# A change to a kernel

A Trainium2 kernel in raw Bass. Each change is traced through the code before it is run; then its result is given, and at the end why.

## The inputs

From the reference program:

~~~python
D_MODEL = 1024
BATCH = 1
SEQ = 256
DEPTH = 2
HEAD_DIM = 64
EPS = 1e-6
SWA_Q_HEADS = 8
SWA_KV_HEADS = 2
SWA_GROUP = SWA_Q_HEADS // SWA_KV_HEADS
WINDOW = 128
BLOCK = 128
SWA_WIDTH = SWA_Q_HEADS * HEAD_DIM
KV_WIDTH = SWA_KV_HEADS * HEAD_DIM
SSM_WIDTH = D_MODEL // 2
SSM_GROUP_CH = 16
SSM_GROUPS = SSM_WIDTH // SSM_GROUP_CH
SSM_STATE = 64
DT_MIN = 0.001
DT_MAX = 0.1
EVEN_IN = SWA_WIDTH + 2 * KV_WIDTH + SSM_WIDTH
EVEN_MIX = SWA_WIDTH + SSM_WIDTH
SB_HEADS = D_MODEL // HEAD_DIM
SB_WIDTH = SB_HEADS * HEAD_DIM
SB_BLOCK = 128
D_FF = -(-8 * D_MODEL // (3 * 256)) * 256
N_EVEN = (DEPTH + 1) // 2
N_ODD = DEPTH // 2
DEPTH_2 = 1
GLA_HEADS = 4
GLA_DK = 64
GLA_DV = 128
GLA_LOWRANK = 16
GLA_TAU = 16.0
GLA_CHUNK = 64
MOBA_HEADS = 8
MOBA_DH = 64
MOBA_BLOCK = 256
MOBA_TOPK = 3
MOBA_QCHUNK = 128
REL_BUCKETS = 32
REL_MAX_DIST = 128
MEM_LEN = 256
MEM_HEADS = 4
MEM_DH = 128
N_GROUPS = 4
EXPERTS_PER_GROUP = 8
N_EXPERTS = N_GROUPS * EXPERTS_PER_GROUP
def setup_inputs(seed=0):
    out = dict(first_inputs(seed))
    for name, value in second_inputs(seed + 1).items():
        if name != "x":
            out[name + "_2"] = value
    return out
def setup_inputs(seed=0):
    import zlib
    import numpy as np
    out = dict(_drawn_inputs(seed))
    spreads = {}
    factors = {'even_norm': 3.682,
     'q_norm': 5.761,
     'k_norm': 8.0,
     'sinks': 4.31,
     'ssm_a_re': 56.502,
     'ssm_c_im': 2.692,
     'ssm_b_glu': 8.0,
     'odd_norm': 2.729,
     'g_mem_2': 8.0,
     'g_mix_2': 3.109,
     'b_alpha_2': 3.601,
     'g_gla_head_2': 3.69,
     'g_cross_2': 8.0,
     'b_router_group_2': 28.896,
     'b_router_expert_2': 57.288,
     'g_final_2': 8.057,
     'g_moe_2': 8.0,
     'w_router_group_2': 2.77,
     'w_router_expert_2': 2.835}
    for name, (base, spread) in spreads.items():
        noise = np.random.default_rng([zlib.crc32(name.encode()), seed]).standard_normal(out[name].shape)
        drawn = base * np.exp(spread * noise) if base else spread * noise
        out[name] = __import__('jax').numpy.asarray(drawn.astype(out[name].dtype))
    for name, factor in factors.items():
        out[name] = (out[name] * factor).astype(out[name].dtype)
    return out
~~~

## The kernel

This version passes the check below. Parts that the changes do not touch are left out, as marked.

~~~python
from contextlib import ExitStack
import math
import numpy as np
import concourse.bass as bass
from concourse import mybir
F32 = mybir.dt.float32
F32R = mybir.dt.float32r
I32 = mybir.dt.int32
U32 = mybir.dt.uint32
ALU = mybir.AluOpType
ACT = mybir.ActivationFunctionType
AX = mybir.AxisListType
P = 128
T = 256
# ... lines 15 to 22 left out
CHUNKS = T // CHUNK
D_FF = 2816
REL_BUCKETS, REL_MAX_DIST = 32, 128
GLA_HEADS, GLA_CHUNK, GLA_TAU = 4, 64, 16.0
MOBA_HEADS = 8
MEM_HEADS = 4
N_GROUPS, PER_GROUP, N_EXPERTS, D_EXPERT = 4, 8, 32, 512
OFF_QG, OFF_KG, OFF_VG, OFF_RG, OFF_ALR = 0, 256, 512, 1024, 1536
OFF_QM, OFF_KM, OFF_VM, OFF_ZG, OFF_ZM = 1552, 2064, 2576, 3088, 4112
SLABS = 12
RING = 6
HI_SLABS = 4
PIECE = 2048
UNIT = 256
FFN_UNITS = D_FF // UNIT
LOOP_UNITS = 4
LOOP_PIECES = 3 * LOOP_UNITS
SLOTS = 32
TEAM = P // SLOTS
TEAMS = N_EXPERTS // TEAM
TEAM_PIECES = TEAM * 6
EXTRA = 10
EXPERT_SLAB = (7, 2, 3, 6, 4, 5, 10, 11, 8, 0, 9, 1)
STREAM = [("u", 2), ("kv", 1), ("q", 2), ("glu", 1), ("even_out_b", 2), ("even_out_a", 2), ("ffn0", 3 * FFN_UNITS),
          ("odd_q0", 2), ("odd_k0", 2), ("odd_v0", 2), ("odd_q1", 2), ("odd_k1", 2), ("odd_v1", 2),
          ("odd_out", 4), ("ffn1", 3 * FFN_UNITS),
          ("g_q", 1), ("g_k", 1), ("g_v", 2), ("g_r", 2), ("m_q", 2), ("m_k", 2), ("m_v", 2),
          ("z", 8), ("proj_g", 2), ("proj_m", 2), ("mix_out", 4),
          ("mem_k", 2), ("c_q", 2), ("mem_v", 2), ("c_out", 2), ("moe", TEAMS * TEAM_PIECES)]
FIRST_PIECE = {}
_n = 0
for _name, _count in STREAM:
    FIRST_PIECE[_name] = _n
    _n += _count
SPLIT_NAMES = (["ffn0"] + [f"odd_{c}{half}" for half in range(2) for c in "qkv"]
               + ["odd_out", "ffn1", "g_q", "g_k", "g_v", "g_r", "m_q", "m_k", "m_v", "z", "proj_g", "proj_m", "mix_out",
                  "mem_k", "c_q", "mem_v", "c_out"])
SPLIT_TILES = ["swa_o", "sb0_o", "sb1_o", "moba_o", "g_oT", "c_o"]
SPLIT_PIECES = [FIRST_PIECE[name] + i for name in SPLIT_NAMES for i in range(dict(STREAM)[name])]
SPLIT_NO = {k: h for h, k in enumerate(SPLIT_PIECES)}
SPLIT_NORMS = (1, 2, 3, 4, 5, 6)
PAIR_BANKS = {("odd_q0", 0): 6, ("odd_q0", 1): 7, ("g_q", 0): 6, ("g_k", 0): 7, ("mem_k", 1): 7, ("c_q", 0): 5, ("c_q", 1): 6, ("router", 0): 5, ("router", 1): 6}
OUT_HI_SLABS = {SLABS - HI_SLABS + SPLIT_NO[FIRST_PIECE["c_out"] + i] % HI_SLABS: i for i in range(2)}
EXPERT_FREE = [None if slab == 7 else FIRST_PIECE["c_q"] + 2 if slab == 6 else
               FIRST_PIECE["c_out"] + OUT_HI_SLABS[slab] + 1 if slab in OUT_HI_SLABS else
               FIRST_PIECE["mem_v"] + 2 if slab >= 8 else
               max(k for k in range(FIRST_PIECE["moe"]) if k % RING == slab) + 1 for slab in EXPERT_SLAB]
VA = ["v", "a"]
ATTENTION = [("_s", ["v"] * 8), ("_pt", VA * 4), ("_o", ["v", "a"])]
def attention_tiles(name):
    return [(name + part, who) for part, who in ATTENTION]
TILE_PLAN = ([("cols", ["v"]), ("norm0", VA * 2), ("u", ["a"] * 2), ("ssm_c", ["v"] * 2), ("kv", ["a"]),
              ("ssm_w", ["a"] * 8), ("q", ["a"]), ("ssm_k", ["a"]), ("q", ["a"]), ("swa_qT", ["a"] * 2), ("swa_kT", ["a"]),
              ("swa_s", ["v"] * 8)]
             + [("glu", ["a"] * 2), ("swa_pt", VA * 4), ("swa_o", ["v"] * 2), ("norm1", ["v"] * 4), ("norm2", ["v"] * 4), ("odd_q0", ["v"] * 2), ("odd_k0", ["v"] * 2), ("sb0_s", ["v"] * 8), ("odd_v0", VA),
                ("odd_q1", ["v"] * 2), ("odd_k1", ["v"] * 2), ("sb0_pt", VA * 4), ("sb0_o", ["v"] * 2), ("sb1_s", ["v"] * 8), ("odd_v1", VA),
# ... lines 79 to 87 stand in the diff
                ("router", ["v"] * 2), ("rank", ["v"])])
TILE_NO, TILE_NAME, TILE_WHO, TILE_COUNT = {}, [], [], {}
for _name, _who in TILE_PLAN:
    for _w in _who:
        _i = TILE_COUNT.get(_name, 0)
        TILE_NO[(_name, _i)] = len(TILE_WHO)
        TILE_COUNT[_name] = _i + 1
        TILE_NAME.append((_name, _i))
        TILE_WHO.append(_w)
ROW_NORM = {0: 0, 1: 8, 2: 16, 3: 24, 4: 32, 6: 40, 7: 48, 5: 56}
ROW_LOADS, MISC_LOADS = 18, 9
RESIDUAL_NO = {"even_out": 0, "ffn0": 1, "odd_out": 2, "ffn1": 3, "mix_out": 4, "c_out": 5, "moe": 6}
ROW_D, ROW_BGLU, ROW_BALPHA, ROW_QN, ROW_KN, ROW_ARE, ROW_AIM, ROW_FINAL, ROWS = 64, 68, 72, 74, 75, 76, 92, 108, 116
ROW_MOE, COLS = ROWS, ROWS + KT
ROUTE_FILLERS = 22, 6
GLU_FILLERS = 56
FILLERS = {}
RAW_NORMS = (1, 2, 3, 4)
RESIDUALS_BEFORE = {1: 1, 2: 2, 3: 3, 4: 4, 6: 5, 7: 6, 8: 7}
def bucket_ranges():
    n = np.arange(T)
    exact = REL_BUCKETS // 2
    nf = np.maximum(n, 1).astype(np.float32)
    large = exact + (np.log(nf / exact) / math.log(REL_MAX_DIST / exact) * (REL_BUCKETS - exact)).astype(np.int32)
    b = np.where(n < exact, n, np.minimum(large, REL_BUCKETS - 1))
    return [(int(k), int(n[b == k].min()), int(n[b == k].max())) for k in np.unique(b)]
class Order:
    def __init__(self, engine, sem):
        self.engine, self.sem, self.count = engine, sem, 0
    def mark(self, instruction):
        self.count += 1
        instruction.then_inc(self.sem, 1)
        return self.count
    def done(self, instruction):
        self.engine.wait_ge(self.sem, self.mark(instruction))
def build(nc, a, out):
    with ExitStack() as ctx:
        def sb(name, shape, dt=F32):
            return ctx.enter_context(nc.sbuf_tensor(name, shape, dt))
        def sb_over(name, shape, first, floats):
            return nc.alloc_sbuf_tensor_at(name, shape, F32R, offset=first + 4 * floats)
        def next_byte():
            return -(-nc.sbuf_base // 32) * 32
        def sem(name):
            return ctx.enter_context(nc.semaphore(name))
        ring_byte = next_byte()
        ring = sb("ring", [P, SLABS, PIECE])
        X = sb("X", [P, 2, D])
        XN = sb("XN", [P, 2, D])
        HT_byte = next_byte()
        HT = sb("HT", [P, KT, T])
        MT_byte = next_byte()
        MT = sb("MT", [P, KT, T])
        ident = sb("ident", [P, P])
        cols = sb("cols", [P, COLS])
        fixed = sb("fixed", [P, 2304])
# ... lines 144 to 207 left out
        m_q, m_k, m_v = at(3072, 4, T), at(4096, 4, T), at(5120, 2, 512)
        g_la, g_b, g_d1, g_d2 = at(6144, 2, T), at(6656, 2, T), at(7168, 2, T), at(7680, 2, T)
        g_x = [at(8192 + 512 * i, 2, T) for i in range(4)]
        g_kl, g_att, g_st, g_o = at(10240, 2, T), at(10752, 2, 4, P), at(11776, 2, 3, P), at(12544, 2, 4, P)
        g_gain = at(13568, 512)
        alrT = at(14080, T)
        S2, PT2 = at(6144, 8, 384), at(9216, 8, 384)
        g_osq = at(14336, 2, 4, P)
        sig = [at(c, 2, T) for c in (15360, 15872, 0, 512, 1024, 1536, 2048, 2560)]
# ... lines 217 to 238 left out
        earlier, ones, slot_no = at(4736, P), at(4864, P), at(4992, TEAM, SLOTS)
# ... lines 240 to 246 left out
        BT = XN[:, :, :].rearrange("p a (h k) -> p (a h) k", k=T)
        ps = ctx.enter_context(nc.psum_tensor("ps", [P, 8, 512], F32))
# ... lines 249 to 258 left out
        bias_stored, bias_loaded = sem("bias_stored"), sem("bias_loaded")
# ... lines 260 to 288 left out
        scored, expd, probs = sem("scores_ready"), sem("exp_ready"), sem("probs_ready")
        gla_y, gla_l, gla_d, gla_e, gla_in = (sem("gla_gate_arg"), sem("gla_log"), sem("gla_decay_args"),
# ... lines 291 to 335 left out
        def wait_all_emptied(eng, name):
            n = TILE_COUNT[name]
            for i in range(max(0, n - 2), n):
                wait_emptied(eng, name, i)
        def over_teams(eng, first, team, lower=None, peel=False):
# ... lines 341 to 359 left out
        ATT = {"moba": 0, "c": 1}
        block = ctx.enter_context(nc.Block())
        @block.sync
        def _(sp):
# ... lines 364 to 497 left out
            for name, off, n in (("g_q", OFF_QG, 1), ("g_k", OFF_KG, 1), ("g_v", OFF_VG, 2), ("g_r", OFF_RG, 2),
                                 ("m_q", OFF_QM, 2), ("m_k", OFF_KM, 2), ("m_v", OFF_VM, 2), ("z", OFF_ZG, 8)):
# ... lines 500 to 513 left out
        def _(pool):
# ... lines 515 to 576 left out
            pool.dma_start(BT, bass.AP(bias_dram.tensor, offset=P - 1, ap=[[383, P], [P * 384, 8], [1, T]]))\
                .then_inc(bias_loaded, 16)
# ... lines 579 to 590 left out
        def _(act):
# ... lines 592 to 624 left out
            def softmax_exp(name, S, heads, spans, scale=1.0):
                act.wait_ge(scored, ATT[name] + 1)
                for k, (c0, c1) in enumerate(spans):
                    for h in range(heads):
                        i = k * heads + h
                        ins = act.activation(S[:, h, c0:c1], S[:, h, c0:c1], ACT.Exp, bias=sm[:, 16 + i:17 + i],
                                             scale=scale, accum_out=sm[:, 32 + i:33 + i])
                return ins
# ... lines 633 to 825 left out
                    act.activation(four(S1, part), four(S1, part), ACT.Exp).then_inc(sb_expd, 1)
                if half == 0:
                    piece_hi_part("odd_v1", 1)
                pt_odd(name, A1, 384)
                for i in range(2):
                    out_hi_part(name + "_o", i, 4 * half + 2 * i)
                if half == 0:
                    for n in (0, 1):
                        piece_hi_part("odd_out", n)
            for n in range(3):
                piece_hi_part("ffn1", n)
            norm_columns_split(3)
            norm_sq(3, X)
            piece_hi_part("ffn1", 3)
            glu(1)
            piece_hi_part("g_q", 0)
            piece_hi_part("g_k", 0)
            piece_hi_part("g_v", 0)
            norm_columns_split(4)
            norm_sq(4, X)
            act.wait_ge(normed, 10)
            def empty_scaled(name, i, dst):
                b = full_tile(act, name, i)
                for tb in range(2):
                    ins = act.activation(dst[:, tb, 256 * i:256 * i + 256], b[:, tb * 256:tb * 256 + 256], ACT.Copy,
                                         scale=ms[:, 26 + tb:27 + tb])
                ins.then_inc(emptied["a"], 1)
            piece_hi_part("g_v", 1)
            piece_hi_part("g_r", 0)
            piece_hi_part("g_r", 1)
            for name, dst, later in (("g_v", g_v, "m_q"), ("g_r", g_r, "m_k")):
                for i in range(2):
                    empty_scaled(name, i, dst)
                    piece_hi_part(later, i)
            wait_emptied(act, "g_r", 1)
            act.activation(at(14336, 2, 512), g_r, ACT.Sigmoid).then_inc(r_sig, 1)
            for later in ("m_v", "z"):
                for i in range(2):
                    piece_hi_part(later, i)
            for i in range(2):
                empty_scaled("m_v", i, m_v)
                piece_hi_part("z", 2 + i)
            act.wait_ge(gla_y, 1)
            o.done(act.activation(g_d1, g_la, ACT.Abs))
            o.done(act.activation(g_d1, g_d1, ACT.Exp, scale=-1.0))
            act.activation(g_d2, g_d1, ACT.Ln, bias=one[:, 0:1]).then_inc(gla_l, 1)
            act.wait_ge(gla_d, 1)
            act.activation(g_x[0], g_d1, ACT.Exp, scale=1.0 / GLA_TAU)
            act.activation(g_x[1], g_d1, ACT.Exp, scale=-1.0 / GLA_TAU)
            act.activation(g_x[2], g_d2, ACT.Exp, scale=1.0 / GLA_TAU)
            act.activation(ssm[:, 21, 0:8], g_b.rearrange("p a (n c) -> p (a n) c", c=GLA_CHUNK)[:, :, GLA_CHUNK - 1],
                           ACT.Exp, scale=1.0 / GLA_TAU)
            act.activation(g_x[3], g_b, ACT.Exp, scale=1.0 / GLA_TAU).then_inc(gla_e, 1)
            def gates(tiles):
                for i in tiles:
                    wait_emptied(act, "z", i)
# ... lines 882 to 895 stand in the diff
                out_hi_part("moba_o", i, 4 + 2 * i)
# ... lines 897 to 903 stand in the diff
            norm_sq(5, mem_raw)
            def merged_hi(i):
                act.wait_ge(summed, i + 1)
                act.activation(HT_hi[:, 2 * i:2 * i + 2, :], HT[:, 2 * i:2 * i + 2, :], ACT.Copy).then_inc(summed_hi, 1)
            piece_hi_part("mix_out", 0)
            piece_hi_part("mix_out", 1)
            merged_hi(0)
            merged_hi(1)
            piece_hi_part("mix_out", 2)
            merged_hi(2)
            merged_hi(3)
            piece_hi_part("mix_out", 3)
            piece_hi_part("mem_k", 0)
            norm_columns_split(5, HTm_hi)
            piece_hi_part("mem_k", 1)
            piece_hi_part("c_q", 0)
            norm_sq(6, X)
            piece_hi_part("c_q", 1)
            empty("mem_k", 1, c_k[:, 2:4, :], 2)
            norm_columns_split(6)
            for i in range(2):
                piece_hi_part("mem_v", i)
            empty("c_q", 1, c_q[:, 2:4, :], 2)
            piece_hi_part("c_out", 0)
            softmax_exp("c", S3, 4, ((0, T), (T, 2 * T)), scale=float(P) ** -0.5).then_inc(expd, 1)
            empty("mem_v", 1, c_v[:, :, 256:512], 2)
            pt_odd("c", PT3, 512, 4)
            piece_hi_part("c_out", 1)
            for i in range(2):
                out_hi_part("c_o", i, 2 * i)
            norm_sq(7, X)
            norm_columns(7)
            act.wait_ge(rt_root, 1)
            for tb in range(2):
                act.activation(XN[:, tb, :].rearrange("p (k c) -> p c k", k=KT),
                               X[:, tb, :].rearrange("p (c k) -> p c k", k=KT), ACT.Copy,
                               scale=ms[:, 32 + tb:33 + tb]).then_inc(normed, 1)
            act.wait_ge(rt_arg, 1)
            for tb in range(2):
                q = rt[:, 128 * tb:128 * tb + 128]
                act.activation(q[:, 88:92], q[:, 32:36], ACT.Exp, bias=q[:, 93:94], accum_out=q[:, 92:93])
                act.activation(q[:, 94:95], q[:, 120:121], ACT.Exp).then_inc(rt_exp, 1)
            def gathered(g):
                act.wait_ge(m_gathered, g * 2 + 1)
                for kt in range(4):
                    act.activation(mGT[:, kt, :], ps[:, 0, kt * P:(kt + 1) * P], ACT.Copy,
                                   scale=moe_gain[:, kt:kt + 1]).then_inc(m_gt["a"], 1)
            def turned(g):
                act.wait_ge(m_turned, g + 1)
                act.activation(mSWT, ps[:, 6, 0:T], ACT.Copy).then_inc(m_swt, 1)
            def first(g):
                gathered(g)
                turned(g)
            def team(g, it, look):
                act.wait_ge(m_gate, g + 1)
                act.activation(mE, ps[:, 2, :], ACT.Sigmoid).then_inc(m_sig, 1)
# ... lines 960 to 979 left out
        def _(pe):
# ... lines 981 to 1143 left out
            def feature_major_split(name, count, hi=HT_hi, lo=HT_lo, first=0, after=None):
                for i in range(first, first + count):
                    wh, wl = split_piece(FIRST_PIECE[name] + i, KT)
                    b = open_tile(pe, name, i)
                    if (name, i) in PAIR_BANKS:
                        pe.wait_ge(residual, 4 * RESIDUALS_BEFORE[6])
                    for f in range(2):
                        for kt in range(KT):
                            if after and i == first and f == kt % 2 == 0:
                                wait_emptied(pe, after, kt // 2)
                            c = slice(f * P, (f + 1) * P)
                            ins = three_passes(b[:, f * T:(f + 1) * T], (wh[:, kt, c], wl[:, kt, c]),
                                               (hi[:, kt, :], lo[:, kt, :]), kt == 0, kt == KT - 1)
                            if i > first and f == kt == 0:
                                ins.then_inc(piece_used, 1)
                    ins.then_inc(bank_full, 1)
                pe.wait_ge(bank_full, full_count(name, first + count - 1))
                pe.nop().then_inc(piece_used, 1)
# ... lines 1162 to 1222 left out
            def scores(name, q, k, heads=range(8)):
                for h in heads:
                    b = open_tile(pe, name + "_s", h)
                    pe.matmul(b[:, 0:T], q(h)[:, P:T], k(h)[:, 0:T], start=True, stop=True)
                    pe.matmul(b[:, T:384], q(h)[:, 0:P], k(h)[:, 0:P], start=True, stop=True).then_inc(bank_full, 1)
# ... lines 1228 to 1319 left out
            scores("swa", lambda h: swa_qT[64 * (h % 2):64 * (h % 2) + 64, h // 2, :],
# ... lines 1321 to 1323 left out
            pe.wait_ge(s_yT, 2)
            feature_major("glu", 1, uT, 4)
            for half in range(2):
                turn_probs("swa", S0, (swa_probs, half + 1), range(4 * half, 4 * half + 4))
            pe.wait_ge(s_mixin, 1)
            output_part("even_out_b", (0,), 2, 2, 1)
            weighted_values("swa", PT0, lambda h, kb: qkv[:, kb, 640 + 64 * (h // 4):704 + 64 * (h // 4)])
            pe.wait_ge(s_mixin, 2)
            even_lo_of = lambda kt: even_lo[:, kt if kt < 4 else kt - 2, :]
            output_part_split("even_out_b", (1,), 3, 2, 1, MT_hi, even_lo_of)
            wait_all_emptied(pe, "swa_o")
            output_part_split("even_out_a", range(2), 0, 2, 1, MT_hi, even_lo_of)
            norm(1, wait=False, closes="even_out")
            glu(0)
            norm(2, wait=False, closes="ffn0")
            feature_major_pair(2, (("odd_q0", 0), ("odd_q0", 1)))
            spread_roots(2)
            feature_major_split("odd_k0", 2)
            for half in range(2):
                name = f"sb{half}"
                wait_all_emptied(pe, f"odd_q{half}")
                wait_all_emptied(pe, f"odd_k{half}")
                scores(name, lambda h: oq[64 * (h % 2):64 * (h % 2) + 64, 4 * half + h // 2, :],
                       lambda h: ok[64 * (h % 2):64 * (h % 2) + 64, 4 * half + h // 2, :])
                token_major_split(f"odd_v{half}", 2)
                if half == 0:
                    feature_major_split("odd_q1", 2)
                    feature_major_split("odd_k1", 2)
                else:
                    output_part_split("odd_out", range(2), 0, 0, 3, MT_hi, odd_lo_of)
                for part in range(2):
                    turn_probs(name, S1, (sb_expd, 2 * half + part + 1), range(4 * part, 4 * part + 4))
                wait_all_emptied(pe, f"odd_v{half}")
                weighted_values(name, A1, lambda h, kb: ov[:, kb, 512 * half + 64 * h:512 * half + 64 * h + 64])
                if half == 0:
                    wait_all_emptied(pe, name + "_o")
            output_part_split("odd_out", range(2, 4), 2, 0, 3, MT_hi, odd_lo_of, tiles="sb1_o")
            norm(3, wait=False, closes="odd_out")
            glu(1)
            norm(4, wait=False, closes="ffn1")
            feature_major_pair(4, (("g_q", 0), ("g_k", 0)))
            spread_roots(4)
            token_major_split("g_v", 2)
            token_major_split("g_r", 2)
            b = open_tile(pe, "g_alr", 0)
            for part in (HT_hi, HT_lo):
                for kt in range(KT):
                    ins = pe.matmul(b[0:16, 0:T], alr_w[:, kt, :], part[:, kt, :].bitcast(F32),
                                    start=(part is HT_hi and kt == 0), stop=(part is HT_lo and kt == KT - 1))
            ins.then_inc(bank_full, 1)
            wait_emptied(pe, "g_alr", 0)
            b = open_tile(pe, "g_a", 0)
            for hp in range(2):
                ins = pe.matmul(b[:, hp * T:(hp + 1) * T], alpha_w[:, hp * P:(hp + 1) * P], alrT[0:16, :],
                                start=True, stop=True)
            ins.then_inc(bank_full, 1)
# ... lines 1380 to 1386 stand in the diff
                for hp in range(2):
                    ins = pe.transpose(b[:, tb * T + hp * P:tb * T + (hp + 1) * P], g_x[2][:, hp, tb * P:(tb + 1) * P],
                                       ident[:, :])
            ins.then_inc(bank_full, 1)
            for odd in range(2):
                b = open_tile(pe, "g_att", odd)
                r = slice(64 * odd, 64 * odd + 64)
                for tb in range(2):
                    for hp in range(2):
                        c = (2 * tb + hp) * P
                        ins = pe.matmul(b[:, c:c + P], g_x[1][r, hp, tb * P:(tb + 1) * P],
                                        g_x[0][r, hp, tb * P:(tb + 1) * P], start=True, stop=True)
                ins.then_inc(bank_full, 1)
            wait_emptied(pe, "g_kT", 0)
            for t, chunks in enumerate(((0, 2), (1,))):
                b = open_tile(pe, "g_kv", t)
                c0 = GLA_CHUNK * t
                for hp, n in ((hp, n) for hp in range(2) for n in chunks):
                    col = hp * 256 + (n // 2) * P
                    for hh in range(2):
                        h = 2 * hp + hh
                        ins = pe.matmul(b[64 * hh:64 * hh + 64, col:col + P],
                                        g_kl[c0:c0 + 64, n // 2, 64 * h:64 * h + 64],
# ... lines 1410 to 1415 stand in the diff
                b = open_tile(pe, "g_o", odd)
                for tb, hp in ((tb, hp) for tb in range(2) for hp in range(2)):
                    h, hh, c = 2 * hp + odd, 64 * odd, (2 * tb + hp) * P
                    pe.matmul(b[:, c:c + P], g_att[:, tb, h, :], g_v[:, tb, h * P:(h + 1) * P],
                              start=True, stop=False, skip_group_check=True)
                    for e in range(2):
                        n = 2 * tb + e
                        if n:
                            ins = pe.matmul(b[64 * e:64 * e + 64, c:c + P],
                                            g_x[3][hh:hh + 64, hp, 64 * n:64 * n + 64],
# ... lines 1426 to 1434 stand in the diff
            for i in range(2):
                b = open_tile(pe, "g_oT", i)
                for hh in range(2):
                    for tb in range(2):
                        ins = pe.transpose(b[:, hh * T + tb * P:hh * T + (tb + 1) * P], g_o[:, tb, 2 * i + hh, :],
                                           ident[:, :])
                ins.then_inc(bank_full, 1)
            feature_major_split("z", 2, first=6)
            wait_all_emptied(pe, "g_oT")
            projection_split("proj_g", MT_hi[:, 0:4, :], mixer_lo[:, 0:4, :])
            wait_all_emptied(pe, "moba_o")
            projection_split("proj_m", MT_hi[:, 4:8, :], mixer_lo[:, 4:8, :])
            output_part_split("mix_out", range(3), 0, 0, 3, HT_hi, lambda kt: HT_lo[:, kt, :], merged)
            norm(5, wait=False)
            output_part_split("mix_out", range(3, 4), 3, 0, 3, HT_hi, lambda kt: HT_lo[:, kt, :], merged)
            output_done("mix_out")
            feature_major_split("mem_k", 2, HTm_hi, HTm_lo, after="norm5")
            norm(6, wait=False)
            feature_major_pair(6, (("c_q", 0), ("c_q", 1)))
            wait_all_emptied(pe, "mem_k")
            for h in range(MEM_HEADS):
                wait_emptied(pe, "c_q", h // 2)
                b = open_tile(pe, "c_s", h)
                for tb in range(2):
                    ins = pe.matmul(b[:, tb * T:(tb + 1) * T], c_q[:, h, tb * P:(tb + 1) * P], c_k[:, h, :],
                                    start=True, stop=True)
                ins.then_inc(bank_full, 1)
            token_major_split("mem_v", 2, HTm_hi, HTm_lo)
            pe.wait_ge(probs, 2)
            for h in range(MEM_HEADS):
                b = open_tile(pe, "c_pt", h)
                for kb in range(2):
                    for tb in range(2):
                        ins = pe.transpose(b[:, kb * T + tb * P:kb * T + (tb + 1) * P],
                                           S3[:, h, tb * T + kb * P:tb * T + (kb + 1) * P], ident[:, :])
                ins.then_inc(bank_full, 1)
            wait_all_emptied(pe, "mem_v")
            for t in range(2):
                b = open_tile(pe, "c_o", t)
                for hh in range(2):
                    h = 2 * t + hh
                    wait_emptied(pe, "c_pt", h)
                    for kb in range(2):
                        ins = pe.matmul(b[:, hh * T:(hh + 1) * T], c_v[:, kb, h * P:(h + 1) * P],
                                        PT3[:, h, kb * T:(kb + 1) * T], start=(kb == 0), stop=(kb == 1))
                ins.then_inc(bank_full, 1)
            output_part_split("c_out", range(2), 0, 0, 1, MT_hi, lambda kt: c_lo[:, kt, :], tiles="c_o")
            norm(7, wait=False, closes="c_out")
            logits = [bank("router", tb)[:, 0:36] for tb in range(2)]
            for kt in range(KT):
                if kt % 2 == 0:
                    wait_emptied(pe, "norm7", kt // 2)
                for tb in range(2):
                    ins = pe.matmul(logits[tb], HT[:, kt, tb * P:(tb + 1) * P], router_w[:, kt, :],
                                    start=(kt == 0), stop=(kt == KT - 1))
                    if kt == KT - 1:
# ... lines 1491 to 1618 left out
        def _(ve):
# ... lines 1620 to 1676 left out
            def masked_scores(name, S, mask, heads=range(8)):
                for h in heads:
                    b = full_tile(ve, name + "_s", h)
                    parts = mask(h)
                    for c0, c1, m in parts:
                        ins = ve.tensor_tensor(S[:, h, c0:c1], b[:, c0:c1], m, ALU.add)
                    ins.then_inc(emptied["v"], 1)
                ve.wait_ge(emptied["v"], emptied_count(name + "_s", heads[-1])[1])
            def maxima(S, heads, spans, scale=1.0, sink=None):
                n = heads * len(spans)
                for k, (c0, c1) in enumerate(spans):
                    c = o.mark(ve.tensor_reduce(sm[:, k * heads:(k + 1) * heads], S[:, :, c0:c1], AX.X, ALU.max))
                ve.wait_ge(v_order, c)
                if sink is not None:
                    o.done(ve.tensor_tensor(sm[:, 0:n], sm[:, 0:n], sink, ALU.max))
                c = o.mark(ve.tensor_scalar(sm[:, 16:16 + n], sm[:, 0:n], -scale, None, ALU.mult))
                if sink is not None:
                    c = o.mark(ve.tensor_tensor(sm[:, 64:64 + n], sink, sm[:, 0:n], ALU.subtract))
                ve.wait_ge(v_order, c)
                ve.nop().then_inc(scored, 1)
            def normalise(S, heads, spans, count, sink=False):
                ve.wait_ge(expd, count)
                n = heads * len(spans)
                if sink:
                    o.done(ve.tensor_tensor(sm[:, 32:32 + n], sm[:, 32:32 + n], sm[:, 48:48 + n], ALU.add))
                o.done(ve.reciprocal(sm[:, 80:80 + n], sm[:, 32:32 + n]))
                for k, (c0, c1) in enumerate(spans):
                    r = sm[:, 80 + k * heads:80 + (k + 1) * heads].unsqueeze(2).to_broadcast([P, heads, c1 - c0])
                    ins = ve.tensor_tensor(S[:, :, c0:c1], S[:, :, c0:c1], r, ALU.mult)
                ins.then_inc(probs, 1)
# ... lines 1707 to 1719 left out
            def piece_lo_part(name, n, it=None):
                k = FIRST_PIECE[name] + n
                h = SPLIT_NO[k]
                ve.wait_ge(hi_made, h + 1 if it is None else it * LOOP_PIECES + (h + 1))
                ve.tensor_tensor(piece_lo[k % RING][:, :], ring[:, k % RING, :],
                                 piece_hi[:, h % HI_SLABS, :].bitcast(F32), ALU.subtract).then_inc(split, 1)
# ... lines 1726 to 1935 left out
            spans = ((0, T), (T, 384))
            by_half = lambda v, half: v.rearrange("p (k h) -> p k h", k=2)[:, :, 4 * half:4 * half + 4]
            def local_maxima(half):
                m, neg, gap, sink = (by_half(v, half) for v in (sm[:, 0:16], sm[:, 16:32], sm[:, 64:80], sinks[:, :]))
                for k, (c0, c1) in enumerate(spans):
# ... lines 1941 to 1947 left out
            def local_normalise(half):
# ... lines 1949 to 1952 left out
                for k, (c0, c1) in enumerate(spans):
                    S = S0[:, 4 * half:4 * half + 4, c0:c1]
# ... lines 1955 to 1960 left out
            masked_scores("swa", S0, local, range(4))
# ... lines 1962 to 1965 left out
            masked_scores("swa", S0, local, range(4, 8))
# ... lines 1967 to 2017 left out
            for half in range(2):
                name = f"sb{half}"
                for part in range(2):
                    masked_scores(name, S1, lambda h: [(0, 384, mask_sb[:, :])], range(4 * part, 4 * part + 4))
# ... lines 2022 to 2031 left out
                for part in range(2):
                    S, A, R = (flat(v[:, 4 * part:4 * part + 4, :]) for v in (S1, A1, R1))
# ... lines 2034 to 2060 left out
            piece_lo_part("g_q", 0)
            piece_lo_part("g_k", 0)
            add_residual(3)
            norm_columns_split(4)
            norm(4, X)
            def by_root(name, i, dst, scale=1.0):
                b = full_tile(ve, name, i).rearrange("p (a t) -> p a t", a=2)
                ve.scalar_tensor_tensor(dst, b, scale, roots[4][1].unsqueeze(1).to_broadcast([P, 2, T]), ALU.mult, ALU.mult)\
                    .then_inc(emptied["v"], 1)
            piece_lo_part("g_v", 0)
            keep_roots(4)
            by_root("g_q", 0, g_q, 0.125)
            piece_lo_part("g_v", 1)
            by_root("g_k", 0, g_k)
            o.mark(ve.memset(g_att, 0.0))
            for name in ("g_r", "m_q"):
                for i in range(2):
                    piece_lo_part(name, i)
            b = full_tile(ve, "g_alr", 0)
            ve.tensor_tensor(alrT[0:16, :], b[0:16, 0:T], roots[4][1][0:16, :], ALU.mult).then_inc(emptied["v"], 1)
            b = full_tile(ve, "g_a", 0)
            for hp in range(2):
                ins = ve.tensor_scalar(g_la[:, hp, :], b[:, hp * T:(hp + 1) * T],
                                       cols[:, ROW_BALPHA + hp:ROW_BALPHA + hp + 1], None, ALU.add)
            ins.then_inc(emptied["v"], 1)
            wait_emptied(ve, "g_a", 0)
            ve.nop().then_inc(gla_y, 1)
            for i in range(2):
                piece_lo_part("m_k", i)
            ve.wait_ge(r_sig, 1)
            re = at(14336, 2, 512)
            c = o.mark(ve.tensor_tensor(re, re, g_r, ALU.mult))
            for i in range(2):
                by_root("m_q", i, m_q[:, 2 * i:2 * i + 2, :], 0.125)
            for i in range(2):
                piece_lo_part("m_v", i)
            for i in range(2):
                by_root("m_k", i, m_k[:, 2 * i:2 * i + 2, :])
            for i in range(4):
                piece_lo_part("z", i)
            ve.wait_ge(gla_l, 1)
            fl = lambda v: v.rearrange("p a b -> p (a b)")
            o.done(ve.scalar_tensor_tensor(fl(g_la), fl(g_la), 0.0, fl(g_d2), ALU.min, ALU.subtract))
            for hp in range(2):
                c = o.mark(ve.tensor_tensor_scan(g_b[:, hp, :], scan_chunks[:, :], g_la[:, hp, :], 0.0,
                                                 ALU.mult, ALU.add))
            ve.wait_ge(v_order, c)
            ch = lambda v: v.rearrange("p a (n c) -> p (a n) c", c=GLA_CHUNK)
            mid = ch(g_b)[:, :, GLA_CHUNK // 2 - 1:GLA_CHUNK // 2].to_broadcast([P, 8, GLA_CHUNK])
            end = ch(g_b)[:, :, GLA_CHUNK - 1:GLA_CHUNK].to_broadcast([P, 8, GLA_CHUNK])
            ve.tensor_tensor(ch(g_d1), ch(g_b), mid, ALU.subtract)
            ve.tensor_tensor(ch(g_d2), end, ch(g_b), ALU.subtract).then_inc(gla_d, 1)
            for i in range(2):
                by_root("z", i, sig[i])
            ve.wait_ge(gla_e, 1)
            wait_emptied(ve, "g_k", 0)
# ... lines 2117 to 2122 stand in the diff
                b = full_tile(ve, "g_att", odd)
                for tb, hp in ((tb, hp) for tb in range(2) for hp in range(2)):
                    c = (2 * tb + hp) * P
                    ins = ve.copy_predicated(g_att[:, tb, 2 * hp + odd, :], causal[:, :], b[:, c:c + P])
                ins.then_inc(emptied["v"], 1)
            b1 = full_tile(ve, "g_kv", 1)
            b02 = bank("g_kv", 0)
            for hp in range(2):
                o.done(ve.tensor_copy(g_st[:, hp, 0, :], b02[:, hp * 256:hp * 256 + P]))
                ins = ve.scalar_tensor_tensor(g_st[:, hp, 1, :], g_st[:, hp, 0, :],
                                              ssm[:, 21, 4 * hp + 1:4 * hp + 2], b1[:, hp * 256:hp * 256 + P],
                                              ALU.mult, ALU.add)
                o.done(ins)
            for hp in range(2):
                ve.scalar_tensor_tensor(g_st[:, hp, 2, :], g_st[:, hp, 1, :], ssm[:, 21, 4 * hp + 2:4 * hp + 3],
                                        b02[:, hp * 256 + P:hp * 256 + 2 * P], ALU.mult, ALU.add)\
# ... lines 2139 to 2144 stand in the diff
            for tb in range(2):
                o.mark(ve.tensor_tensor(gsq[:, tb], g_o[:, tb], g_o[:, tb], ALU.mult))
            ve.wait_ge(v_order, o.count)
            for tb in range(2):
# ... lines 2149 to 2164 stand in the diff
            ve.wait_ge(v_order, o.count)
            ve.wait_ge(gain_loaded, 16)
            for tb in range(2):
                o.mark(ve.tensor_tensor(g_o[:, tb], g_o[:, tb], gg, ALU.mult))
# ... lines 2169 to 2177 stand in the diff
                out_lo_part("moba_o", i, 4 + 2 * i, mixer_lo[:, 4 + 2 * i:6 + 2 * i, :])
            for i in range(2):
                out_lo_part("g_oT", i, 2 * i, mixer_lo[:, 2 * i:2 * i + 2, :])
            piece_lo_part("proj_g", 0)
            piece_lo_part("proj_g", 1)
            by_root("z", 6, sig[6])
            piece_lo_part("proj_m", 0)
            by_root("z", 7, sig[7])
            piece_lo_part("proj_m", 1)
            for i in range(4):
                b = full_tile(ve, "proj_g", i).rearrange("p (a b) -> p a b", a=2)
                ve.wait_ge(z_sig, i + 1)
                ve.tensor_tensor(HT[:, 2 * i:2 * i + 2, :], b, sig[i], ALU.mult).then_inc(emptied["v"], 1)
                if i == 2:
                    piece_lo_part("mix_out", 0)
            wait_emptied(ve, "proj_g", 3)
            piece_lo_part("mix_out", 1)
            for i in range(4):
                b = full_tile(ve, "proj_m", i).rearrange("p (a b) -> p a b", a=2)
                t = ptmp[:, i % 2, :].rearrange("p (a b) -> p a b", a=2)
                ve.wait_ge(z_sig, i + 5)
                ve.tensor_tensor(t, b, sig[4 + i], ALU.mult).then_inc(emptied["v"], 1)
                wait_emptied(ve, "proj_m", i)
                h = HT[:, 2 * i:2 * i + 2, :]
                ve.tensor_tensor(h, h, t, ALU.add).then_inc(summed, 1)
                ve.wait_ge(summed_hi, i + 1)
                ve.tensor_tensor(HT_lo[:, 2 * i:2 * i + 2, :], h, HT_hi[:, 2 * i:2 * i + 2, :].bitcast(F32), ALU.subtract)\
                    .then_inc(merged, 1)
                if i == 2:
                    piece_lo_part("mix_out", 2)
            norm(5, mem_raw)
            piece_lo_part("mix_out", 3)
            piece_lo_part("mem_k", 0)
            norm_columns_split(5, HTm_hi, HTm_lo)
            piece_lo_part("mem_k", 1)
            add_residual(4)
            piece_lo_part("c_q", 0)
            norm(6, X)
            piece_lo_part("c_q", 1)
            empty("mem_k", 0, c_k[:, 0:2, :], 2)
            norm_columns_split(6)
            for i in range(2):
                piece_lo_part("mem_v", i)
            empty("c_q", 0, c_q[:, 0:2, :], 2)
            for h in range(MEM_HEADS):
                empty("c_s", h, S3[:, h, :])
            wait_emptied(ve, "c_s", 3)
            spans = ((0, T), (T, 2 * T))
            maxima(S3, 4, spans, scale=float(P) ** -0.5)
            empty("mem_v", 0, c_v[:, :, 0:256], 2)
            piece_lo_part("c_out", 0)
            normalise(S3, 4, spans, 2)
            pt_even("c", PT3, 512, 4)
            for i in range(2):
                out_lo_part("c_o", i, 2 * i, c_lo[:, 2 * i:2 * i + 2, :])
            piece_lo_part("c_out", 1)
# ... lines 2234 to 2379 left out
~~~

## The check

Each version is built for the chip and then run in the instruction-level simulator with its race detector on. The run must end, and the outputs must be finite and agree with the reference within bounds. A version can fail by a data race, a semaphore race, a deadlock, NaN or inf, wrong values, a read of memory that it has not written, or a refusal by the build. The simulator fills memory that was never written with NaN and refuses most reads of bytes that still belong to an earlier tile.

## Change 1, to the kernel above

~~~diff
--- before.py
+++ after.py
@@ -79,9 +79,9 @@
                 ("sb1_pt", VA * 4), ("sb1_o", ["v"] * 2)]
              + [("norm3", ["v"] * 4), ("norm4", ["v"] * 4),
                 ("g_q", ["v"]), ("g_k", ["v"]), ("g_v", ["a"] * 2), ("g_r", ["a"] * 2), ("g_alr", ["v"]),
-                ("g_a", ["v"]), ("m_q", ["v"] * 2), ("m_k", ["v"] * 2), ("m_v", ["a"] * 2), ("z", ["v"] * 2),
-                ("g_kT", ["v"]), ("g_att", ["v"] * 2), ("g_kv", ["v"] * 2), ("g_o", ["a"] * 2)]
-             + [("moba_s", ["v"] * 8), ("z", ["v"] * 4), ("moba_pt", VA * 4), ("moba_o", ["v"] * 2),
+                ("g_a", ["v"]), ("m_q", ["v"] * 2), ("m_k", ["v"] * 2), ("m_v", ["a"] * 2), ("z", ["v"] * 3),
+                ("g_kT", ["v"]), ("g_att", ["v"] * 2), ("g_kv", ["v"] * 2), ("z", ["v"])]
+             + [("moba_s", ["v"] * 8), ("g_o", ["a"] * 2), ("z", ["v"] * 2), ("moba_pt", VA * 4), ("moba_o", ["v"] * 2),
                 ("g_oT", ["v"] * 2), ("z", ["v"] * 2), ("proj_g", ["v"] * 4), ("proj_m", ["v"] * 4),
                 ("norm5", ["v"] * 4), ("mem_k", VA), ("norm6", ["v"] * 4), ("c_q", VA),
                 ("c_s", ["v"] * 4), ("mem_v", VA), ("c_pt", VA * 2), ("c_o", ["v"] * 2), ("norm7", VA * 2),
@@ -882,14 +882,14 @@
                     act.activation(sig[i], sig[i], ACT.Sigmoid).then_inc(z_sig, 1)
                     if i < 4:
                         piece_hi_part("z", 4 + i)
-            gates((0, 1))
+            gates((0, 1, 2, 3))
+            softmax_exp("moba", S2, 8, ((0, T), (T, 384))).then_inc(expd, 1)
             for odd in range(2):
                 b = full_tile(act, "g_o", odd).rearrange("p (b h v) -> p b h v", b=2, h=2)
                 for tb in range(2):
                     ins = act.activation(g_o[:, tb, odd::2, :], b[:, tb], ACT.Copy)
                 ins.then_inc(emptied["a"], 1)
-            softmax_exp("moba", S2, 8, ((0, T), (T, 384))).then_inc(expd, 1)
-            gates((2, 3, 4, 5))
+            gates((4,))
             pt_odd("moba", PT2, 384)
             piece_hi_part("proj_g", 0)
             for i in range(2):
@@ -897,7 +897,7 @@
             for i in range(2):
                 out_hi_part("g_oT", i, 2 * i)
             piece_hi_part("proj_g", 1)
-            gates((6,))
+            gates((5, 6))
             piece_hi_part("proj_m", 0)
             gates((7,))
             piece_hi_part("proj_m", 1)
@@ -1380,7 +1380,7 @@
             feature_major_split("m_q", 2)
             feature_major_split("m_k", 2)
             token_major_split("m_v", 2)
-            feature_major_split("z", 2)
+            feature_major_split("z", 3)
             pe.wait_ge(gla_in, 1)
             b = open_tile(pe, "g_kT", 0)
             for tb in range(2):
@@ -1410,6 +1410,10 @@
                                         g_v[c0:c0 + 64, n // 2, h * P:(h + 1) * P], start=True, stop=True,
                                         skip_group_check=True)
                 ins.then_inc(bank_full, 1)
+            feature_major_split("z", 1, first=3)
+            wait_all_emptied(pe, "g_kv")
+            scores("moba", lambda h: m_q[64 * (h % 2):64 * (h % 2) + 64, h // 2, :],
+                   lambda h: m_k[64 * (h % 2):64 * (h % 2) + 64, h // 2, :])
             pe.wait_ge(gla_st, 1)
             wait_all_emptied(pe, "g_att")
             for odd in range(2):
@@ -1426,9 +1430,7 @@
                                             g_st[hh:hh + 64, hp, n - 1, :], start=False, stop=True,
                                             skip_group_check=True)
                 ins.then_inc(bank_full, 1)
-            scores("moba", lambda h: m_q[64 * (h % 2):64 * (h % 2) + 64, h // 2, :],
-                   lambda h: m_k[64 * (h % 2):64 * (h % 2) + 64, h // 2, :])
-            feature_major_split("z", 4, first=2)
+            feature_major_split("z", 2, first=4)
             turn_probs("moba", S2, (probs, 1))
             weighted_values("moba", PT2, lambda h, kb: m_v[:, kb, 64 * h:64 * h + 64])
             pe.wait_ge(gla_out, 1)
@@ -2117,6 +2119,8 @@
             for x, s in zip(g_x, (g_q, g_k, g_k, g_q)):
                 ins = ve.tensor_tensor(x, x, s, ALU.mult)
             ins.then_inc(gla_in, 1)
+            ve.wait_ge(gla_in, 1)
+            by_root("z", 2, sig[2])
             empty("g_kT", 0, g_kl, 2)
             ve.wait_ge(v_order, o.count)
             for odd in range(2):
@@ -2139,6 +2143,13 @@
                     .then_inc(emptied["v"], 1)
             wait_emptied(ve, "g_kv", 1)
             ve.nop().then_inc(gla_st, 1)
+            by_root("z", 3, sig[3])
+            ve.wait_ge(bias_loaded, 16)
+            masked_scores("moba", S2, lambda h: [(0, T, BT[:, h, :]), (T, 384, BT[:, h, P:T])])
+            maxima(S2, 8, spans)
+            for i in range(4, 6):
+                piece_lo_part("z", i)
+            normalise(S2, 8, spans, 1)
             wait_emptied(ve, "g_o", 1)
             gg = g_gain.rearrange("p (h v) -> p h v", h=4)
             gsq = arena[:, 9216:10240].rearrange("p (b h v) -> p b h v", b=2, h=4)
@@ -2149,16 +2160,8 @@
                 o.mark(ve.tensor_reduce(sm[:, 100 + 4 * tb:104 + 4 * tb], gsq[:, tb], AX.X, ALU.add))
             ve.wait_ge(v_order, o.count)
             ve.tensor_scalar(sm[:, 100:108], sm[:, 100:108], 1.0 / P, None, ALU.mult).then_inc(head_sq, 1)
-            ve.wait_ge(bias_loaded, 16)
-            masked_scores("moba", S2, lambda h: [(0, T, BT[:, h, :]), (T, 384, BT[:, h, P:T])])
-            maxima(S2, 8, spans)
-            for i in range(4, 6):
-                piece_lo_part("z", i)
             ve.wait_ge(head_sq, 1)
             rsqrt(sm[:, 100:108], sm[:, 140:148])
-            for i in (2, 3):
-                by_root("z", i, sig[i])
-            normalise(S2, 8, spans, 1)
             for tb in range(2):
                 r = sm[:, 140 + 4 * tb:144 + 4 * tb].unsqueeze(2).to_broadcast([P, 4, P])
                 o.mark(ve.tensor_tensor(g_o[:, tb], g_o[:, tb], r, ALU.mult))
@@ -2169,9 +2172,9 @@
             ve.wait_ge(v_order, o.count)
             ve.tensor_tensor(g_o.rearrange("p b h v -> p b (h v)"), g_o.rearrange("p b h v -> p b (h v)"), re,
                              ALU.mult).then_inc(gla_out, 1)
-            for i in range(4, 6):
-                by_root("z", i, sig[i])
+            by_root("z", 4, sig[4])
             piece_lo_part("z", 6)
+            by_root("z", 5, sig[5])
             pt_even("moba", PT2, 384)
             piece_lo_part("z", 7)
             for i in range(2):
~~~

### Trace

1. Hunks in order.
- TILE_PLAN: new tile order is z0-2, g_kT, g_att0-1, g_kv0-1, z3, moba_s0-7, g_o0-1, z4-5, moba_pt, moba_o, g_oT, z6-7. Tile numbers, bank rotation and `emptied` counts shift.
- Act, first hunk: `gates((0,1,2,3))`, then `softmax_exp("moba", S2...)`, then the g_o copies, then `gates((4,))`. Touches sig, S2, sm, `scored`, `expd`, `z_sig`, `hi_made`.
- Act, second hunk: gate 5 moves beside gate 6.
- PE, first hunk: z0-2 run before `gla_in`.
- PE, second hunk: z3, `wait_all_emptied(pe, "g_kv")` and the moba scores go ahead of the `gla_st` wait and the g_o matmuls.
- PE, third hunk: z4-5 follow g_o.
- Vector, first hunk: new `ve.wait_ge(gla_in, 1)` and `by_root("z", 2, sig[2])`.
- Vector, second hunk: sig[3], `masked_scores` into S2, `maxima`, lo parts z4-5 and `normalise` move ahead of `wait_emptied(ve, "g_o", 1)`.
- Vector, third hunk: the old copies of those lines go.
- Vector, fourth hunk: `piece_lo_part("z", 6)` sits between sig[4] and sig[5].

2. Addresses, in floats per partition, taking `at(first, *shape)` as first plus the product of the shape. The definition of `at` is left out; the printed offsets tile this way (6144, 6656, 7168, 7680 for 2×256).
- S2 = `at(6144, 8, 384)`: 6144 to 9216. Head h covers 6144+384h to 6528+384h.
- g_la, g_b, g_d1, g_d2: 6144 to 8192. g_x[0] 8192-8704, g_x[1] 8704-9216, g_x[2] 9216-9728, g_x[3] 9728-10240.
- g_kl 10240-10752, g_att 10752-11776, g_st 11776-12544, g_o 12544-13568.
- PT2 = `at(9216, 8, 384)`: 9216 to 12288. gsq: 9216-10240.
- sig[2] 0-512, sig[3] 512-1024, sig[4] 1024-1536, sig[5] 1536-2048.

3. Does the earlier S2 write clobber what the g_o matmuls read? They read `g_att`, `g_v`, `g_x[3]` and `g_st`. g_x[3] starts at 9728, above the end of S2 at 9216, and g_att and g_st lie higher still. The address of g_v is left out. S2 overlaps g_x[0] and g_x[1], read by the g_att matmuls. Vector passes `full_tile(ve, "g_att", odd)` for both tiles before `masked_scores`, and those tiles are full only on the last matmul's `bank_full`. The Trainium skill, page "TensorE: Matmul & The Clock Gate", states that matmuls complete in program order. The act reads of g_d1, g_d2 and g_b end before `gla_e`, which vector waits on earlier. S2 is free when head 0 is written at 6144.

4. Does sig[2] at 0-512 overwrite live data? The addresses of g_q and g_k are left out. Their printed last reader is `ve.tensor_tensor(x, x, s, ALU.mult)` with s = g_q, g_k, g_k, g_q, and the last carries `then_inc(gla_in, 1)`. The new `ve.wait_ge(gla_in, 1)` stands between that loop and the sig[2] write, so the write starts after the reads complete. sig[3] comes later on the same engine, after that wait. sig[4] and sig[5] keep their place after the `gla_out` instruction.

5. Tile order per emptier against TILE_PLAN. Vector now empties z0, z1, z2, g_kT, g_att0-1, g_kv (two increments in the `hp` loop), z3, moba_s0-7, z4, z5, even moba_pt, moba_o, g_oT, z6, z7. That equals the plan's "v" order. Act empties m_v, g_o0-1, odd moba_pt, also in plan order. PE opens z0-2, g_kT, g_att, g_kv, z3, moba_s, g_o, z4-5, moba_pt, moba_o, g_oT, z6-7. All three lists match. z tiles total 3+1+2+2 = 8, equal to `("z", 8)`.

6. Counters. `piece_used` from z: 3 pieces give 2 inner increments plus 1 nop, 1 piece gives 1, 2 pieces give 2, 2 give 2, total 8. `hi_made`: z0-3 early, z4-7 inside gates 0-3, then proj_g, in stream order. `split`: z0-3, z4-5, z6, z7, proj_g, in order. `z_sig`: gates 0,1,2,3,4,5,6,7, so `wait_ge(z_sig, i + 1)` and `i + 5` still mean the same gates. `scored`, `expd` and `probs` each get their first increment from moba, as `ATT["moba"] + 1` = 1 requires.

7. Can hi-slab reuse form a cycle? `h % HI_SLABS` with 4 slabs means hi z4 reuses the slab of z0, z5 of z1, z6 of z2, z7 of z3. The body of `piece_hi_part` is left out. Gate i waits for tile z_i emptied and then makes hi z(4+i), whose slab PE finished with when z_i filled. Gate 3 needs vector's sig[3], which needs PE z3, which needs lo z3, made before `gla_l`. With RING = 6, z7 reuses the ring slot of z1, z6 that of z0, both released before `gla_in`. PE z2 needs hi z2, made after the m_v empties, and lo z2, neither dependent on `gla_in`. No edge points backward.

8. Why move gate 5? `piece_hi_part("proj_g", 0)` takes the slab of z4, used by PE before `turn_probs`. Act order: exp, g_o copies, gate 4, pt_odd. PE order: scores, g_o, z4, z5, `turn_probs` on `(probs, 1)`. Vector order: maxima, lo z4-5 (hi made in gates 0-1), `normalise` waiting `expd` ≥ 1, g_o wait. Act's exp needs only gate 3 and `scored`. Gate 4 needs sig[4], which follows the g_o copies on vector. Vector's sig[5] needs PE z5, which needs lo z5 and a bank, both released earlier. Every wait has a producer upstream.

9. PSUM rotation. `open_tile` is left out, so bank numbers cannot be formed. The delicate point is `b02 = bank("g_kv", 0)`: both g_kv increments come in the last loop, and each reads b02, while b1 was read before under `o.done`. So g_kv0's bank is free only at the second increment. The tiles after g_kv1 are z3, then moba_s0. With a two-deep rotation z3 takes g_kv0's bank; `full_count` and `range(max(0, n - 2), n)` do not settle the depth. The new `wait_all_emptied(pe, "g_kv")` stands after z3 and before the scores. That covers every depth of three or more, where a moba_s tile reuses g_kv0's bank. Depth two would leave z3 gated only by the first increment; the deciding lines are left out. The old `gla_st` wait that guarded this stays before g_o.

10. gsq and PT2. gsq writes 9216-10240 over g_x[3] after `wait_emptied(ve, "g_o", 1)`, so the g_o matmuls are done. `probs` now fires before gsq is written, so can act write PT2 over gsq early? `pt_odd` follows `gates((4,))`, whose `wait_emptied(act, "z", 4)` needs vector's sig[4], issued after the gsq reduces completed at `ve.wait_ge(v_order, o.count)`. That wait orders PT2 after gsq, and after the g_att and g_st reads. `pt_even` is later on vector.

11. Neighbours. sm columns 0-48 and 80-96 for moba are disjoint from 100-108 and 140-148. `ve.wait_ge(head_sq, 1)` still precedes `rsqrt`. `bias_loaded` moved with `masked_scores`. `spans` was set to `((0, T), (T, 384))` earlier on vector. `turn_probs` reads S2 after `probs`. No operand, shape or allocation is new.

12. Weighing. The printed lines show no certain fault. Possible ones: bank reuse of g_kv0 by z3 under an unseen rotation, then an unseen wait cycle. The riskiest new accesses are act's PT2 write over gsq, closed by `gates((4,))`, and moba_s reusing g_kv0's bank, closed by `wait_all_emptied(pe, "g_kv")`. The version is expected to pass.

Verdict before the run: it passes the check (chance of passing: 77 in 100).

### Result

The version passed the check.

## Why change 1 passed

A near version failed with a data race:

~~~text
PsumBankConflict: PSUM bank conflict (core 0): PE WRITE(ps) and the earlier DVE READ(ps) both use PSUM bank 0, partitions 0-31, and nothing orders them: the earlier instruction is DVE instruction #625 and engine PE is only synchronized with DVE instructions through #624.
[cut]
~~~

From that version to this one:

~~~diff
--- before.py
+++ after.py
@@ -1412,4 +1412,5 @@
                 ins.then_inc(bank_full, 1)
             feature_major_split("z", 1, first=3)
+            wait_all_emptied(pe, "g_kv")
             scores("moba", lambda h: m_q[64 * (h % 2):64 * (h % 2) + 64, h // 2, :],
                    lambda h: m_k[64 * (h % 2):64 * (h % 2) + 64, h // 2, :])
~~~

The weakest place is the bank of tile ("g_kv", 0). Vector reads it as `b02 = bank("g_kv", 0)`. The last `for hp in range(2)` loop holds two `scalar_tensor_tensor` instructions. Each reads `b02`, and each does `then_inc(emptied["v"], 1)`. TILE_PLAN counts the first increment as g_kv 0 emptied, yet the hp = 1 instruction still reads that bank.

Before the change, `pe.wait_ge(gla_st, 1)` protected these lines, since `gla_st` follows `wait_emptied(ve, "g_kv", 1)`. The change moves `scores("moba", ...)` ahead of that wait. The line `wait_all_emptied(pe, "g_kv")` restores the order: with n = 2 it waits for tiles 0 and 1, so for both increments.

The near version lacks this line. Its message has PE synchronized with DVE through #624 and writing bank 0 unordered against the read by #625. These are likely the hp = 0 and hp = 1 instructions, and the write is likely a moba_s matmul.

The rule comes from the message: a PE write and a DVE read of one bank and 32-partition quadrant must be ordered. The Trainium skill, page "PSUM — Partial Sum Buffer", agrees: two engines on one bank and 32-partition quadrant at the same time collide, with an error and wrong reads. Either version on a chip: not run.

The trace in hindsight. Step 9 decided it: it found that both g_kv increments read `b02` and named `wait_all_emptied(pe, "g_kv")` as the guard before the scores.

Step 7 is false in "hi z2, made after the m_v empties": `piece_hi_part("z", 2 + i)` at i = 0 follows only m_v tile 0's empty and precedes tile 1's.

The pass settles, in the simulator, step 12's two doubts: z3 raised no conflict on g_kv 0's bank, and no wait cycle formed. Steps 2 and 4 rested on the left-out `at` and the g_q and g_k addresses, step 7 on `piece_hi_part`, and step 9 on `open_tile`.

To carry over. When matmuls that open new PSUM tiles move ahead of an existing wait, check for each recently used bank which increment counts as its release and whether a later instruction still reads it. The wait before a moved matmul that writes that bank and 32-partition quadrant must cover that last reader.
